# A change to a kernel

A Trainium2 kernel in Tile. Each change is traced through the code before it is run; then its result is given, and at the end why.

## The inputs

From the reference program:

~~~python
D_MODEL = 1024
BATCH = 1
SEQ = 256
DEPTH = 2
D_MIX = D_MODEL
D_FF = 2816
NSA_HEADS = 8
NSA_KV_GROUPS = 2
NSA_HEAD_DIM = 64
NSA_GROUP_SIZE = NSA_HEADS // NSA_KV_GROUPS
NSA_OUT = NSA_HEADS * NSA_HEAD_DIM
NSA_KV_DIM = NSA_KV_GROUPS * NSA_HEAD_DIM
CMP_BLOCK = 32
CMP_STRIDE = 16
SLC_BLOCK = 64
SLC_TOPK = 8
WINDOW = 512
Q_BLOCK = 128
POOL_WINDOWS = (2, 4, 8, 16)
POOL_GROUPS = 4
POOL_GROUP_DIM = 64
POOL_DIM = POOL_GROUPS * POOL_GROUP_DIM
GLA_HEADS = 4
GLA_KEY_DIM = 32
GLA_VAL_DIM = 64
GLA_GATE_RANK = 16
GLA_TAU = 16.0
GLA_CHUNK = 64
GLA_QK = GLA_HEADS * GLA_KEY_DIM
GLA_OUT = GLA_HEADS * GLA_VAL_DIM
IN_SPLITS = (NSA_OUT, NSA_KV_DIM, NSA_KV_DIM, NSA_KV_DIM, NSA_KV_DIM, NSA_KV_DIM, NSA_KV_DIM,
             3 * NSA_HEADS, POOL_DIM, GLA_QK, GLA_QK, GLA_OUT, GLA_GATE_RANK, GLA_OUT)
D_IN = NSA_OUT + 6 * NSA_KV_DIM + 3 * NSA_HEADS + POOL_DIM + 2 * GLA_QK + 2 * GLA_OUT + GLA_GATE_RANK
ALPHA = (2.0 * DEPTH) ** 0.25
LN_EPS = 1e-5
def setup_inputs(seed: int = 0) -> dict:
    key = jax.random.key(seed)
    ks = jax.random.split(key, 16)
    nrm = lambda k, shape, s: jax.random.normal(k, shape, jnp.float32) * s
    L = DEPTH
    return {
        "x": nrm(ks[0], (BATCH, SEQ, D_MODEL), 1.0),
        "ln_g": 1.0 + nrm(ks[1], (L, 3, D_MODEL), 0.05),
        "ln_b": nrm(ks[2], (L, 3, D_MODEL), 0.01),
        "ffn_wg": nrm(ks[3], (L, 2, D_MODEL, D_FF), D_MODEL ** -0.5),
        "ffn_wu": nrm(ks[4], (L, 2, D_MODEL, D_FF), D_MODEL ** -0.5),
        "ffn_wd": nrm(ks[5], (L, 2, D_FF, D_MODEL), BETA * D_FF ** -0.5),
        "w_in": nrm(ks[6], (L, D_MODEL, D_IN), D_MODEL ** -0.5),
        "w_out": nrm(ks[7], (L, D_MIX, D_MODEL), BETA * D_MIX ** -0.5),
        "cmp_pe": nrm(ks[8], (L, 2, CMP_BLOCK, NSA_HEAD_DIM), 0.1),
        "cmp_w1": nrm(ks[9], (L, 2, CMP_BLOCK * NSA_HEAD_DIM, NSA_HEAD_DIM), (CMP_BLOCK * NSA_HEAD_DIM) ** -0.5),
        "cmp_w2": nrm(ks[10], (L, 2, NSA_HEAD_DIM, NSA_HEAD_DIM), NSA_HEAD_DIM ** -0.5),
        "pool_w": nrm(ks[11], (L, POOL_GROUPS, POOL_GROUP_DIM, POOL_GROUP_DIM), POOL_GROUP_DIM ** -0.5),
        "pool_scale": 1.0 + nrm(ks[12], (L, POOL_DIM), 0.1),
        "gla_wa2": nrm(ks[13], (L, GLA_GATE_RANK, GLA_QK), GLA_GATE_RANK ** -0.5),
        "gla_ba": nrm(ks[14], (L, GLA_QK), 0.1),
        "gla_norm_g": 1.0 + nrm(ks[15], (L, GLA_OUT), 0.05),
    }
def setup_inputs(seed=0):
    import zlib
    import numpy as np
    out = dict(_drawn_inputs(seed))
    spreads = {}
    factors = {'cmp_pe': 5.413, 'gla_wa2': 3.987, 'gla_ba': 8.0, 'gla_norm_g': 7.548}
    for name, (base, spread) in spreads.items():
        noise = np.random.default_rng([zlib.crc32(name.encode()), seed]).standard_normal(out[name].shape)
        drawn = base * np.exp(spread * noise) if base else spread * noise
        out[name] = __import__('jax').numpy.asarray(drawn.astype(out[name].dtype))
    for name, factor in factors.items():
        out[name] = (out[name] * factor).astype(out[name].dtype)
    return out
~~~

## The kernel

This version passes the check below. Parts that the changes do not touch are left out, as marked.

~~~python
from contextlib import ExitStack
import numpy as np
import concourse.bass as bass
import concourse.tile as tile
from concourse import mybir
import concourse._compat as _compat
def _warn_once_fixed(msg, *args, **kwargs):
    pass
_compat.warn_once_per_call_stack = _warn_once_fixed
_compat.log.warn_once_per_call_stack = _warn_once_fixed
bass.log.warn_once_per_call_stack = _warn_once_fixed
F32 = mybir.dt.float32
F32R = mybir.dt.float32r
BF16 = mybir.dt.bfloat16
U8 = mybir.dt.uint8
AF = mybir.ActivationFunctionType
ALU = mybir.AluOpType
AX = mybir.AxisListType
L = 2
D = 1024
DFF = 2816
NCH = DFF // 256
ALPHA = (2.0 * L) ** 0.25
LN_EPS = 1e-5
RMS_EPS = 1e-6
BIG = 1e30
GELU_C = 0.7978845608028654
POOL_WINDOWS = (2, 4, 8, 16)
W3 = 296
PLAN = ("a2 T0 b2 S4 1 a3 5 b3 6 T2 d0 7 d1 3 4 2 S6 d2 1 5 T4 d3 6 a10 7 b10 3 4 2 "
        "S8 1 d4 5 T6 6 d5 T10 7 d6 3 4 2 d7 T8").split()
LAST = (10, 8, 9)
WARM = ((7, 512), (4, 128))
WIN_ORDER = (3, 0, 1, 2, 4)
ORDER = ("""
g0*4 k0*2 g0 k0 xa k0 xb g0 g1*4 k1 k0 g1 k1*3 q0 k1 g1 q0*3 v0 q0 v0 c a0 v0*2 q1 a0 v0 q1*2 c a0 v0 q1 v1 e0 a0 v1 q1 v1
a0 e0 v1 a0 a1 r1*2 a0 v1 r1 a1 r1 v1 a1 r0*2 a1 v1 r0 e1 a1 r0 a1 l0 p0 w0*2 a1 l0 p0 w0 a1 e1 w0 a1 l1 p1 w0 a1 l1 p1
w0 a1 w0*2 s free w1*8
""")
TAGS = {
    "b2": (("c0", "c1", "qm"), 4),
    "b1": (("zr", "sq", "pl", "c2", "gr", "kv"), 3),
    "b05": (("c3", "az", "mn", "gaT", "qt", "kt", "kq"), 6),
    "P": (("P",), 4),
    "pT": (("pT",), 3),
}
def build(ctx, tc, d):
    nc = tc.nc
    PE, ACT, DVE, POOL = nc.tensor, nc.scalar, nc.vector, nc.gpsimd
    cst = ctx.enter_context(tc.tile_pool(name="cst", bufs=1))
    wp = ctx.enter_context(tc.tile_pool(name="wp", bufs=1))
    act = ctx.enter_context(tc.tile_pool(name="act", bufs=1))
    mix = ctx.enter_context(tc.tile_pool(name="mix", bufs=2))
    psum = ctx.enter_context(tc.tile_pool(name="psum", bufs=2, space=bass.MemoryType.PSUM))
    X = []
    ident = cst.tile([128, 128], F32, name="ident")
    nc.scalar.dma_start(out=ident, in_=d["ident"])
    ACT.preload_act_table_set("silu_and_others")
    def load_x(t, h):
        if h == 0:
            X.append(act.tile([128, D], F32, name=f"x{t}"))
        s = slice(h * 512, (h + 1) * 512)
        nc.sync.dma_start(out=X[t][:, s], in_=d["x"][0, t * 128:(t + 1) * 128, s])
    def const(name, shape, dt=F32):
        c = cst.tile(shape, dt, name=name)
        nc.sync.dma_start(out=c, in_=d[name])
        return c
    cau = cst.tile([128, 256], F32, name="cau")
    POOL.memset(cau[:, 0:128], 0.0)
    glam = cst.tile([128, 128], U8, name="glam")
    K = {}
    def late_constants():
        for nm, shape in (("cmask", [128, 2, 16]), ("mask8", [128, 8]), ("hmask", [128, 4]),
                          ("band", [128, 4, 128]), ("bandp", [128, 2, 4, 16])):
            K[nm] = const(nm, shape)
        nc.sync.dma_start(out=cau[:, 128:256], in_=d["cau"])
        tl = mix.tile([128, 128], F32, name="glamf", tag="b2", bufs=4)
        nc.sync.dma_start(out=tl, in_=d["glam"])
        DVE.tensor_copy(out=glam, in_=tl)
    warmed = []
    last_pe = [None]
    def warm_up():
        for n, w in WARM[len(warmed):][:1]:
            warmed.append(bank("acc", 1) if not warmed else warmed[0])
            for i in range(n):
                last_pe[0] = PE.matmul(warmed[0][:, :w], zw[:, 0:128], zw[:, :w], start=True, stop=True)
    zw = mix.tile([128, 512], BF16, name="zw", tag="b2", bufs=4)
    DVE.memset(zw, 0.0)
    ones = cst.tile([128, 64], F32, name="ones")
    POOL.memset(ones, 1.0)
    mhalf = cst.tile([128, 4], F32, name="mhalf")
# ... lines 92 to 94 left out
    for t in range(2):
        vbd.append(cst.tile([128, 2, 2, 64], F32, name=f"vbd{t}"))
        a = cst.tile([128, 4, 128], F32, name=f"at{t}")
        POOL.memset(a, 0.0)
        ats.append(a)
    grep = cst.tile([128, 4, 2, 16], F32, name="grep")
    POOL.memset(grep, 0.0)
    units = []
    def halves(src, w):
        units.append(lambda: [split_half(a, w) for a in src])
    def gate_up(l, f, c, q):
        return [d["wgu"][l, f, c, 2 * q + h] for h in range(2)]
    def seven(l, f, c):
        b11, b12, b21, b22 = [], [], [], []
        def load(to, src, pool, name, tags, bufs):
            whole = cst.tile([128, 2, 1024], F32, name=name, tag=tags) if pool is cst and len(tags[0]) == 1 else None
            for i, (a, tag) in enumerate(zip(src, tags)):
                to.append(whole[:, i] if whole is not None else pool.tile([128, 1024], F32, name=name, tag=tag, bufs=bufs))
                last_dma[0] = nc.sync.dma_start(out=to[-1], in_=a)
        def less(a, b, to):
            for x, y, z in zip(a, b, to):
                DVE.tensor_sub(out=z, in0=x, in1=y)
        def parts(ts):
            return [split_tile(x, 1024) for x in ts]
        def f1():
            load(b11, gate_up(l, f, c, 0), cst, "fa", ("ksh", "ksl"), 1)
            return parts(b11)
        def f5():
            load(b12, gate_up(l, f, c + 1, 0), cst, "fb", "s_w1", 1)
            less(b12, b11, b11)
            return parts(b11)
        def f6():
            load(b22, gate_up(l, f, c + 1, 1), mix, "fc", ("pT", "pT"), 3)
            less(b22, b11, b11)
            return parts(b11)
        def f7():
            less(b22, b12, b12)
            return parts(b12)
        def f4():
            load(b21, gate_up(l, f, c, 1), wp, "raw", ("raw", "raw"), 4)
            less(b21, b11, b11)
            return parts(b11)
        return {"1": f1, "5": f5, "6": f6, "7": f7, "3": lambda: parts(b22), "4": f4, "2": lambda: parts(b21)}
    for l in range(L):
        def ffn_units(f):
            def down(c):
                if c >= 0:
                    halves([d["wd"][l, f, (2 * c + h) * 128:(2 * c + h + 1) * 128, :] for h in range(2)], 1024)
            for c, q in ((0, 0), (1, 0), (0, 1), (1, 1)) if (l, f) == (0, 0) else ((0, 0), (0, 1), (1, 0), (1, 1)):
                halves(gate_up(l, f, c, q), 1024)
            for x in PLAN:
                if x[0] == "S":
                    fs = seven(l, f, int(x[1:]))
                elif x[0] in "ab":
                    halves(gate_up(l, f, int(x[1:]), "ab".index(x[0])), 1024)
                elif x[0] == "d":
                    down(int(x[1:]))
                elif x[0] != "T":
                    units.append(fs[x])
            for c in LAST:
                down(c)
        ffn_units(0)
        for c in WIN_ORDER:
            for q in range(2):
                if c == 3:
                    halves([d["win3"][l, 2 * q + h] for h in range(2)], 2 * W3)
                else:
                    halves([d["win"][l, min(c, 3), 2 * q + h] for h in range(2)], 1024)
        for q in range(4):
            halves([d["wout"][l, (2 * q + h) * 128:(2 * q + h + 1) * 128, :] for h in range(2)], 1024)
        ffn_units(1)
    made = []
    last_dma = [None]
    def split_tiles():
        return (wp.tile([128, 1024], F32R, name="wh", bufs=8), wp.tile([128, 1024], F32R, name="wl", bufs=8))
    def split_tile(raw, w):
        wh, wl = split_tiles()
        ACT.activation(out=wh[:, :w], in_=raw[:, :w], func=AF.Copy)
        DVE.tensor_sub(out=wl[:, :w], in0=raw[:, :w], in1=wh[:, :w].bitcast(F32))
        return wh, wl
    def after(ins):
        return tc.issue_after(ins.ins) if ins else ExitStack()
    def split_half(src, w, parts=1, between=None, later=(None, None)):
        raw = wp.tile([128, 1024], F32, name="raw", bufs=4)
        wh, wl = split_tiles()
        for i in range(parts):
            s = slice(i * w // parts, (i + 1) * w // parts)
            if between or not i:
                p = s if between else slice(0, w)
                last_dma[0] = nc.sync.dma_start(out=raw[:, p], in_=src[:, p])
            if between:
                between[i]()
            hi, lo = later if i or not between else (None, None)
            with after(hi):
                ACT.activation(out=wh[:, s], in_=raw[:, s], func=AF.Copy)
            with after(lo):
                DVE.tensor_sub(out=wl[:, s], in0=raw[:, s], in1=wh[:, s].bitcast(F32))
        return wh, wl
    def split_weights(n):
        while len(made) < min(n, len(units)):
            made.append(units[len(made)]())
    pos = [0, 0]
    ahead = [1]
    def unit(t):
        u = pos[t]
        pos[t] += 1
        split_weights(u + 1 + ahead[0])
        return made[u]
    def both():
        u = unit(0)
        assert unit(1) is u
        return u
    pinned = [False]
    def pe(ins):
        if pinned[0]:
            tc.keep_in_program_order(ins)
        last_pe[0] = ins
    def mm3(ps, xh, xl, wh, wl, start, stop):
        pe(PE.matmul(ps, xh, wh, start=start, stop=False))
        pe(PE.matmul(ps, xh, wl, start=False, stop=False))
        pe(PE.matmul(ps, xl, wh, start=False, stop=stop))
    def split(hi, lo, src):
        h = ACT.activation(out=hi, in_=src, func=AF.Copy)
        return h, DVE.tensor_sub(out=lo, in0=src, in1=hi.bitcast(F32))
    class Bank:
        def __init__(self):
            self.first = None
        def mm(self, out, lhsT, rhs):
            if self.first is None:
                self.first = PE.matmul(out, lhsT, rhs, start=True, stop=False, skip_group_check=True)
                pe(self.first)
            else:
                with tc.issue_after(self.first.ins):
                    pe(PE.matmul(out, lhsT, rhs, start=False, stop=True, skip_group_check=True))
    def bank(kind, t):
        return psum.tile([128, 512], F32, name=f"{kind}{t}", bufs=2 if kind == "acc" else 1)
    def transposes(t, srcs, kind="tr"):
        p = bank(kind, t)
        for i, s in enumerate(srcs):
            pe(PE.transpose(p[:, i * 128:(i + 1) * 128], s, ident))
        return p
    XT = [None, None]
    x_parts = []
    def make_xT(t, qs=(0, 1), sums=None):
        if 0 in qs:
            XT[t] = (act.tile([128, 8, 128], F32R, name=f"xh{t}"), act.tile([128, 8, 128], F32R, name=f"xl{t}"))
        xh, xl = XT[t]
        for q in qs:
            p = transposes(t, [X[t][:, (4 * q + i) * 128:(4 * q + i + 1) * 128] for i in range(4)], ("tr", "acc")[q])
            x_parts.append(split(xh[:, 4 * q:4 * q + 4, :], xl[:, 4 * q:4 * q + 4, :], p.rearrange("p (a b) -> p a b", a=4)))
            if sums is not None:
                if (t, q) != (1, 1):
                    f = sums[t, q] = mix.tile([128, 512], F32, name=f"a{t}{q}", tag=("c40", "c41", "at011")[2 * t + q], bufs=1)
                    ACT.activation(out=f, in_=p, func=AF.Copy)
                else:
                    f = sums["s"] = mix.tile([128, 512], F32, name="s1", tag="vblk", bufs=1)
                    DVE.tensor_add(out=f, in0=p, in1=sums[1, 0])
    def make_sums(sums):
        s1, a11, a12, a21 = sums["s"], sums[0, 0], sums[0, 1], sums[1, 0]
        big = wp.tile([128, 2, 2, 4, 128], F32R, name="sb", tag="fb", bufs=1)
        def parts(f, i):
            tl = (mix.tile([128, 2, 4, 128], F32R, name=f"sa{i}", tag=("qs0", "qs1")[i], bufs=1) if i < 2
                  else big[:, i - 2])
            split(tl[:, 0], tl[:, 1], f.rearrange("p (a b) -> p a b", a=4))
            return tl[:, 0], tl[:, 1]
        first = parts(s1, 0)
        DVE.tensor_sub(out=s1, in0=s1, in1=a11)
        DVE.tensor_sub(out=a21, in0=a11, in1=a21)
        DVE.tensor_sub(out=a12, in0=a12, in1=s1)
        yield first
        yield parts(s1, 1)
        yield parts(a21, 2)
        yield parts(a12, 3)
    lnp = {}
    def ln_params(l, i):
        if (l, i) not in lnp:
            r = []
            for nm in ("ln_g", "ln_b"):
                tl = act.tile([128, D], F32, name="lnp_" + nm)
                src = d[nm][l, i]
                src = bass.AP(tensor=src.tensor, offset=src.offset, ap=[[0, 128], [1, D]])
                (nc.gpsimd if l + i else nc.sync).dma_start(out=tl, in_=src)
                r.append(tl)
            lnp[l, i] = r
        return lnp[l, i]
    def layer_norm(t, accs, l, i):
        g, b = ln_params(l, i)
        x = X[t]
        st = mix.tile([128, 2, 6], F32, name=f"st{t}", bufs=1)
        for h in range(2):
            s = slice(h * 512, (h + 1) * 512)
            DVE.scalar_tensor_tensor(out=x[:, s], in0=x[:, s], scalar=ALPHA, in1=accs[h], op0=ALU.mult, op1=ALU.add)
            DVE.bn_stats(out=st[:, h, :], in_=x[:, s])
        mv = mix.tile([128, 2], F32, name=f"mv{t}", bufs=1)
        DVE.bn_aggr(out=mv, in_=st)
        ve = mix.tile([128, 2], F32, name=f"ve{t}", bufs=1)
        DVE.tensor_scalar(out=ve[:, 0:1], in0=mv[:, 1:2], scalar1=LN_EPS, scalar2=None, op0=ALU.add)
        POOL.tensor_tensor(out=ve[:, 1:2], in0=ve[:, 0:1], in1=mhalf[:, 0:1], op=ALU.pow)
        for h in range(2):
            s = slice(h * 512, (h + 1) * 512)
            DVE.scalar_tensor_tensor(out=x[:, s], in0=x[:, s], scalar=mv[:, 0:1], in1=g[:, s], op0=ALU.subtract,
                                     op1=ALU.mult)
            DVE.scalar_tensor_tensor(out=x[:, s], in0=x[:, s], scalar=ve[:, 1:2], in1=b[:, s], op0=ALU.mult,
                                     op1=ALU.add)
            if (l, i) == (L - 1, 2):
                nc.sync.dma_start(out=d["out"][0, t * 128:(t + 1) * 128, s], in_=x[:, s])
    class Ffn:
        def __init__(self, l, i, sums):
            self.l, self.i, self.sums = l, i, sums
            self.ps, self.hh, self.h = {}, {}, {}
            self.accs = [[], []]
            self.cc = 0
            self.free = [("g", 0), ("g", 1), ("tr", 0), ("tr", 1)]
        def bank(self):
            which = self.free.pop(0)
            return which, bank(*which)
        def glu(self, t, c, q):
            u = unit(t)
            for h in range(2):
                self.quarter(t, c, q, h, u)
            if q:
                self.gate(t, c)
        def quarter(self, t, c, q, h, u):
            xh, xl = XT[t]
            if (q, h) == (0, 0):
                self.ps[t, c] = self.bank() if c else (None, bank("acc", t))
            which, ps = self.ps[t, c]
            wh, wl = u[h]
            for kk in range(2):
                k = 4 * q + 2 * h + kk
                s = slice(kk * 512, kk * 512 + 512)
                mm3(ps, xh[:, k, :], xl[:, k, :], wh[:, s], wl[:, s], k == 0, k == 7)
        def gate(self, t, c):
            which, ps = self.ps.pop((t, c))
            if c % 2 == 0:
                hh = cst.tile([128, 2, 256], F32, name=f"hh{t}", tag=("zA", "zB")[t])
                self.hh[t, c // 2] = [hh[:, 0], hh[:, 1]]
            with tc.high_priority():
                sg = act.tile([128, 256], F32, name="sg", bufs=2)
                ACT.activation(out=sg, in_=ps[:, 0:256], func=AF.Silu)
                DVE.scalar_tensor_tensor(out=self.hh[t, c // 2][c % 2], in0=sg, scalar=0.5, in1=ps[:, 256:512],
                                         op0=ALU.mult, op1=ALU.mult)
            if which:
                self.free.append(which)
        def product(self, ps, x, first=True):
            xh, xl = x
            u = both()
            for h in range(2):
                wh, wl = u[h]
                for kk in range(2):
                    k = 2 * h + kk
                    s = slice(kk * 512, kk * 512 + 512)
                    for n, (a, w) in enumerate(((xh, wh), (xh, wl), (xl, wh))):
                        pe(PE.matmul(ps, a[:, k, :], w[:, s], start=first and k == 0 and n == 0, stop=k == 3 and n == 2,
                                     skip_group_check=True))
        def plan(self):
            a = [[tuple(p[:, 4 * q:4 * q + 4] for p in XT[t]) for q in range(2)] for t in range(2)]
            left = {"1": a[0][0], "2": a[0][1], "4": a[1][1]}
            sums = make_sums(self.sums)
            def f32():
                self.cc += 1
                return mix.tile([128, 512], F32, name="cc", tag=("vblk", "cc", "c40", "at011", "c41")[self.cc % 5], bufs=1)
            def copy(b):
                r = f32()
                ACT.activation(out=r, in_=b, func=AF.Copy)
                return r
            for x in PLAN:
                if x[0] == "S":
                    c = int(x[1:])
                    (w1, b1), (w5, b5) = self.bank(), self.bank()
                    if not m0 and c == 8:
                        with tc.issue_after(last_dma[0].ins):
                            late_constants()
                            m0.append(Mix(0))
                            ln_params(0, 0)
                elif x[0] in "abTd":
                    for t in range(2):
                        if x[0] == "T":
                            self.h_T(t, int(x[1:]) // 2)
                        elif x[0] == "d":
                            self.down(t, int(x[1:]))
                        else:
                            self.glu(t, int(x[1:]), "ab".index(x[0]))
                    continue
                else:
                    if x in "5673" and x not in left:
                        left[x] = next(sums)
                    self.product(b1 if x in "1674" else b5, left[x], x in "152")
                with tc.high_priority():
                    if x == "1":
# ... lines 385 to 394 left out
                    elif x == "2":
                        DVE.tensor_add(out=c11, in0=b5, in1=c11)
                        self.gated(0, c, c11)
                        self.free.append(w5)
                    elif x == "4":
                        self.gated(1, c, b1, f32())
                        self.free.append(w1)
        def gated(self, t, c, x, to=None):
            if to is None:
                to = x
            ACT.activation(out=to[:, 0:256], in_=x[:, 0:256], func=AF.Silu)
            DVE.scalar_tensor_tensor(out=to[:, 0:256], in0=to[:, 0:256], scalar=0.5, in1=x[:, 256:512], op0=ALU.mult,
                                     op1=ALU.mult)
            self.hh.setdefault((t, c // 2), [None, None])[c % 2] = to
        def h_T(self, t, g):
# ... lines 410 to 412 left out
            n = 2 * len(src)
            which, p = self.bank()
            for i, x in enumerate(x[:, j * 128:(j + 1) * 128] for x in src for j in range(2)):
                pe(PE.transpose(p[:, i * 128:(i + 1) * 128], x, ident))
            with tc.high_priority():
                hi = mix.tile([128, 4, 128], F32R, name="hi", tag="P", bufs=4)
                lo = mix.tile([128, 4, 128], F32R, name="lo", tag="b2", bufs=4)
                split(hi[:, 0:n], lo[:, 0:n], p[:, 0:128 * n].rearrange("p (a b) -> p a b", a=n))
            self.h[t, g] = (hi, lo)
            self.free.append(which)
        def down(self, t, c):
            accs = self.accs[t]
            if c == 0:
                accs.extend([bank("acc", t), bank("acc", t)])
            u = unit(t)
            hi, lo = self.h[t, c // 2]
            order = [(kk, h) for kk in range(2) for h in range(2)]
            if c == LAST[-1]:
                order.sort(key=lambda o: o[1])
            for kk, h in order:
                wh, wl = u[kk]
                s = slice(h * 512, h * 512 + 512)
                k = 2 * (c % 2) + kk
                mm3(accs[h], hi[:, k, :], lo[:, k, :], wh[:, s], wl[:, s],
                    c == 0 and kk == 0, c == LAST[-1] and kk == 1)
        def middle(self):
            ahead[0] = 3
            pinned[0] = True
            self.plan()
            ahead[0] = 1
            pinned[0] = False
        def end(self, t, sums):
            for c in LAST:
                self.down(t, c)
            layer_norm(t, self.accs[t], self.l, self.i)
            if (self.l, self.i) != (L - 1, 2) and (t, self.i) != (1, 0):
                make_xT(t, sums=sums)
    def layer_small(l):
        s = {}
        q = nc.gpsimd if l else nc.sync
        def ld(nm, shape, src):
            tl = cst.tile(shape, F32, name="s_" + nm)
            q.dma_start(out=tl, in_=src)
            s[nm] = tl
        ld("wa2", [128, 128], d["wa2"][l])
        ld("cols", [128, 3], d["cols"][l])
        ng = d["gla_norm_g"][l]
        ld("ng", [128, 256], bass.AP(tensor=ng.tensor, offset=ng.offset, ap=[[0, 128], [1, 256]]))
        ld("pe", [128, 2, 8, 4], d["pe"][l])
        ld("w1", [128, 16, 128], d["w1"][l])
        ld("w2k", [128, 128], d["w2k"][l])
        ld("w2v", [128, 64], d["w2v"][l])
        ld("pw", [128, 2, 128], d["pw"][l])
        return s
    class Mix:
        def __init__(self, l):
            self.l = l
            self.sm = layer_small(l)
            self.t = [dict(), dict()]
            self.sums = {}
            self.zA = cst.tile([128, 8, 16, 4], F32, name="zA")
            self.zB = cst.tile([128, 8, 16, 4], F32, name="zB")
            self.ksh = cst.tile([128, 2, 2, 256], F32R, name="ksh")
            self.ksl = cst.tile([128, 2, 2, 256], F32R, name="ksl")
    def mt(t, name, shape, dt=F32):
        for tag, (names, n) in TAGS.items():
            if name in names:
                return mix.tile(shape, dt, name=f"{name}{t}", tag=tag, bufs=n)
        return mix.tile(shape, dt, name=f"{name}{t}", bufs=1)
    def win_mm(m, t, n, kind):
        xh, xl = XT[t]
        ps = bank(kind, t)
        for q in range(2):
            u = unit(t)
            for h in range(2):
                wh, wl = u[h]
                for kk in range(2):
                    k = 4 * q + 2 * h + kk
                    s = slice(kk * n, kk * n + n)
                    mm3(ps[:, :n], xh[:, k, :], xl[:, k, :], wh[:, s], wl[:, s], k == 0, k == 7)
                yield "last" if k == 7 else None
        return ps
    def chunk_gates(m, t):
        v, sm = m.t[t], m.sm
        ps = yield from win_mm(m, t, W3, "g")
        grs = v["grs"] = mt(t, "grs", [128, 256])
        c3 = mt(t, "c3", [128, 128])
        ACT.activation(out=c3, in_=ps[:, 168:296], func=AF.Copy)
        if t == 0:
            silu = ACT.activation(out=grs, in_=ps[:, 0:256], func=AF.Silu)
            with tc.issue_after(silu.ins):
                m.table = ACT.preload_act_table_set("natural_log_exp_and_others")
        else:
            gr = mt(t, "gr", [128, 256])
            ACT.activation(out=gr, in_=ps[:, 0:256], func=AF.Copy)
        eg = v["eg"] = mt(t, "eg", [128, 3, 4, 2])
        egf = eg.rearrange("p a b c -> p (a b c)")
        with tc.issue_after(m.table.ins):
            ACT.activation(out=egf, in_=c3[:, 104:128], func=AF.Exp, scale=-1.0)
        DVE.tensor_scalar(out=egf, in0=egf, scalar1=1.0, scalar2=None, op0=ALU.add)
        if t == 1:
            ACT.activation(out=grs, in_=gr, func=AF.Exp, scale=-1.0)
            DVE.tensor_scalar(out=grs, in0=grs, scalar1=1.0, scalar2=None, op0=ALU.add)
            DVE.reciprocal(out=grs, in_=grs)
            POOL.tensor_mul(out=grs, in0=grs, in1=gr)
        POOL.tensor_mul(out=grs, in0=grs, in1=sm["ng"])
        yield
        p = transposes(t, [c3])
        gaT = mt(t, "gaT", [128, 128])
        DVE.tensor_copy(out=gaT, in_=p[:, 0:128])
        yield
        zp = bank("tr", t)
        pe(PE.matmul(zp[:, 0:128], sm["wa2"], gaT, start=True, stop=True))
        az = mt(t, "az", [128, 128])
        mn = mt(t, "mn", [128, 128])
        ba = sm["cols"][:, 0:1]
        ACT.activation(out=az, in_=zp[:, 0:128], func=AF.Abs, bias=ba)
        DVE.tensor_scalar(out=mn, in0=zp[:, 0:128], scalar1=ba, scalar2=0.0, op0=ALU.add, op1=ALU.min)
        ACT.activation(out=az, in_=az, func=AF.Exp, scale=-1.0)
        ACT.activation(out=az, in_=az, func=AF.Ln, bias=1.0)
        DVE.tensor_sub(out=mn, in0=mn, in1=az)
        bc = mt(t, "bc", [128, 128])
        for c in range(2):
            s = slice(c * 64, c * 64 + 64)
            DVE.tensor_tensor_scan(out=bc[:, s], data0=ones, data1=mn[:, s], initial=0.0, op0=ALU.mult, op1=ALU.add)
        bl = mt(t, "bl", [128, 2])
        DVE.tensor_scalar(out=bl, in0=bc[:, 63:128:64], scalar1=1.0 / 16, scalar2=None, op0=ALU.mult)
        eb = v["eb"] = mt(t, "eb", [128, 128])
        enb = v["enb"] = mt(t, "enb", [128, 128])
        ekh = v["ekh"] = mt(t, "ekh", [128, 128])
        ACT.activation(out=eb, in_=bc, func=AF.Exp, scale=1.0 / 16)
        ACT.activation(out=enb, in_=bc, func=AF.Exp, scale=-1.0 / 16)
        for c in range(2):
            s = slice(c * 64, c * 64 + 64)
            ACT.activation(out=ekh[:, s], in_=bc[:, s], func=AF.Exp, scale=-1.0 / 16, bias=bl[:, c:c + 1])
    def chunk_keys(m, t):
        sm = m.sm
        ps = yield from win_mm(m, t, 512, "acc")
        c0 = mt(t, "c0", [128, 4, 2, 64])
        ACT.activation(out=c0, in_=ps[:, 0:256].rearrange("p (a d) -> p a d", a=4)[:, :, None, :].to_broadcast([128, 4, 2, 64]),
                       func=AF.Copy)
        kv = mt(t, "kv", [128, 256])
        ACT.activation(out=kv, in_=ps[:, 256:512], func=AF.Copy)
        yield
        p = transposes(t, [c0[:, i].rearrange("p a d -> p (a d)") for i in range(4)])
        p2 = transposes(t, [kv[:, 0:128], kv[:, 128:256]], "acc")[:, 0:256].rearrange("p (a b) -> p a b", a=2)
        pk = p.rearrange("p (b g c) -> p g b c", b=2, g=2)
        ts = slice(t * 128, (t + 1) * 128)
# ... lines 561 to 571 left out
    def compress(m):
        sm = m.sm
        hp = bank("tr", 1)
        for ab, z in ((0, m.zA), (1, m.zB)):
            for pp in range(8):
                pe(PE.matmul(hp[:, 0:60], sm["w1"][:, ab * 8 + pp, :], z[:, pp, ab:ab + 15, :].rearrange("p a b -> p (a b)"),
                             start=(ab == 0 and pp == 0), stop=(ab == 1 and pp == 7)))
        xg = mt("", "xg", [128, 2, 15])
        for kv in range(2):
# ... lines 581 to 590 left out
        DVE.tensor_copy(out=grep[:, :, :, 0:15], in_=gs[:, None, :, :].to_broadcast([128, 4, 2, 15]))
        yield
        kp = bank("acc", 1)
        gflat = grep.rearrange("p a b c -> p (a b c)")
        pe(PE.matmul(kp[:, 0:128], sm["w2k"], gflat, start=True, stop=True))
        pe(PE.matmul(kp[:, 128:192], gflat, sm["w2v"], start=True, stop=True))
        kcb = m.kcb = mt("", "kcb", [128, 2, 2, 16], F32R)
        split(kcb[:, :, 0], kcb[:, :, 1], kp[:, 0:32].rearrange("p (a b) -> p a b", a=2))
# ... lines 599 to 601 left out
    def chunk_values(m, t):
        v, l = m.t[t], m.l
        eb, enb, ekh = v["eb"], v["enb"], v["ekh"]
        ps = yield from win_mm(m, t, 512, "acc")
        ACT.activation(out=vbd[t], in_=ps[:, 0:256].rearrange("p (b g c) -> p b g c", b=2, g=2), func=AF.Copy)
        c2 = mt(t, "c2", [128, 256])
        DVE.tensor_copy(out=c2, in_=ps[:, 256:512])
        yield
        p = transposes(1 - t, [c2[:, 0:128], c2[:, 128:256]])
        gqT, gkT = p[:, 0:128], p[:, 128:256]
# ... lines 612 to 621 left out
        qm2 = qm.rearrange("p c h q -> p c (h q)")
        yield
        a1 = bank("tr", 1 - t)
        bk = Bank()
        bk.mm(a1[:, 0:256], kt, qm2[:, 0, :])
        bk.mm(a1[:, 256:512], kq, qm2[:, 1, :])
        at = ats[t]
        for c in range(2):
            s = slice(c * 64, c * 64 + 64)
            DVE.copy_predicated(out=at[:, :, s], mask=glam[:, None, s].to_broadcast([128, 4, 64]),
                                data=a1[:, c * 256:(c + 1) * 256].rearrange("p (a b) -> p a b", a=4))
        if t == 0:
            kh0 = m.kh0 = mt(t, "kh0", [128, 128])
            DVE.tensor_scalar(out=kh0[:, 0:64], in0=kq[:, 0:64], scalar1=eb[:, 127:128], scalar2=None, op0=ALU.mult)
            DVE.tensor_mul(out=kh0[:, 64:128], in0=gkT[:, 64:128], in1=ekh[:, 64:128])
        else:
            kh0 = m.kh0
            kh1 = mt(t, "kh1", [128, 128])
            DVE.tensor_scalar(out=kh1, in0=kh0, scalar1=eb[:, 63:64], scalar2=None, op0=ALU.mult)
            yield
            a3 = bank("tr", 1 - t)
            pe(PE.matmul(a3[:, 0:256], kh0, qm2[:, 0, :], start=True, stop=True))
            pe(PE.matmul(a3[:, 256:512], kh1, qm2[:, 1, :], start=True, stop=True))
            at01 = v["at01"] = mt(t, "at01", [128, 4, 128])
            for c in range(2):
                ACT.activation(out=at01[:, :, c * 64:(c + 1) * 64],
                               in_=a3[:, c * 256:(c + 1) * 256].rearrange("p (a b) -> p a b", a=4), func=AF.Copy)
    def chunk_queries(m, t):
        v = m.t[t]
        ps = yield from win_mm(m, t, 512, "g")
        qs = v["qs"] = mt(t, "qs", [128, 8, 128], F32R)
        ps8 = ps.rearrange("p (a d) -> p a d", a=8)
        for q in range(2):
            c1 = mt(t, "c1", [128, 4, 2, 64])
            ACT.activation(out=c1, in_=ps8[:, 4 * q:4 * q + 4, None, :].to_broadcast([128, 4, 2, 64]), func=AF.Copy)
            if q == 0:
                c10 = c1
                continue
            yield
        for q, c1 in enumerate((c10, c1)):
            p = transposes(t, [c1[:, i].rearrange("p a d -> p (a d)") for i in range(4)], ("tr", "acc")[q])
            p4 = p.rearrange("p (a b) -> p a b", a=4)
            o = qs[:, 4 * q:4 * q + 4, :]
            ACT.activation(out=o, in_=p4, func=AF.Copy, scale=-0.125)
            DVE.scalar_tensor_tensor(out=o[64:128], in0=p4[64:128], scalar=-0.125, in1=o[64:128].bitcast(F32), op0=ALU.mult,
                                     op1=ALU.subtract)
    def chunk_rest(m, t):
        v = m.t[t]
        ps = yield from win_mm(m, t, 512, "g")
        c4 = v["c4"] = mt(t, "c4", [128, 512])
        ACT.activation(out=c4, in_=ps, func=AF.Copy)
    def cat_tiles(m, t):
        v = m.t[t]
        if "cat" not in v:
            v["cat"] = (act.tile([128, 8, 128], F32R, name=f"ch{t}", tag=f"xh{t}"),
                        act.tile([128, 8, 128], F32R, name=f"cl{t}", tag=f"xl{t}"))
        return v["cat"]
    def attention(m, t):
        v = m.t[t]
        qs, eg = v["qs"], v["eg"]
        cf = mt(t, "cf", [128, 4, 2, 2])
        sums = mt(t, "sums", [128, 4, 2, 2])
        mx = mt(t, "mx", [128, 4, 2, 2])
        if t == 0:
            items = [(j, (0, 1)) for j in range(4)]
            nk = 128
        else:
            items = [(j, (g,)) for j in range(4) for g in range(2)]
            nk = 256
        ng = 512 // nk
        P = {}
        def softmax(i):
            j, gs = items[i]
            gsl = slice(gs[0], gs[-1] + 1)
            sc = bank(("acc", "g")[i % 2], t)
            sc3 = sc.rearrange("p (a b) -> p a b", a=ng)
            bk = Bank()
            for n, g in enumerate(gs):
                for kk in (m.ksh, m.ksl):
                    bk.mm(sc3[:, 2 * n:2 * n + 2, :], qs[:, 2 * j + g, :], kk[:, g, :, 0:nk])
            pj = P[i] = mt(t, "P", [128, ng, nk])
            cfv = cf[:, j, gsl, :].rearrange("p a b -> p (a b)")
# ... lines 704 to 714 left out
        PT = {}
        def transpose_p(i):
            pj = P.pop(i).rearrange("p a b -> p (a b)")
            p = transposes(t, [pj[:, k * 128:(k + 1) * 128] for k in range(4)])
            j, gs = items[i]
            if j % 2 == 0:
                PT[j // 2, gs[0]] = mt(t, "pT", [128, 4, 2, 128])
            ACT.activation(out=PT[j // 2, gs[0]][:, :, j % 2, :], in_=p.rearrange("p (a b) -> p a b", a=4), func=AF.Copy)
        def values(i):
            j, gs = items[i]
            if j % 2 == 0 or gs[-1] == 0:
                return
            if not op:
                op.append(bank("acc", t))
            jj = j // 2
            pts = (PT[jj, 0], PT.pop((jj, 0))) if t == 0 else (PT.pop((jj, 0)), PT.pop((jj, 1)))
            for br in range(2):
                for k in range(t + 1):
                    for g in range(2):
                        n = (g * 2 + br) if t == 0 else (br * 2 + k)
                        bks[g].mm(op[0][g * 64:(g + 1) * 64, jj * 256:(jj + 1) * 256], vbd[k][:, br, g, :],
                                  pts[g][:, n].rearrange("p a b -> p (a b)"))
        n = len(items)
        softmax(0)
        softmax(1)
        yield
        for i in range(n):
            transpose_p(i)
            if i + 2 < n:
                softmax(i + 2)
            if i and i < n - 1:
                values(i - 1)
            yield
        values(n - 1)
        yield
        for j in range(4):
            with tc.issue_after(bks[0].first.ins):
                bks[1].mm(op[0][:, j * 128:(j + 1) * 128], m.vblk[:, 2 * j:2 * j + 2, :].rearrange("p a b -> p (a b)"),
                          v["pcT"])
        cth, ctl = cat_tiles(m, t)
        split(cth[:, 0:4, :], ctl[:, 0:4, :], op[0].rearrange("p (a b) -> p a b", a=4))
    def compressed(m, t):
        v = m.t[t]
        qs, eg = v["qs"], v["eg"]
        kcb = m.kcb
        sc = bank("tr", 1 - t)
        bk = Bank()
        for h in range(8):
            bk.mm(sc[:, h * 32:(h + 1) * 32], qs[:, h, :], kcb[:, h % 2].rearrange("p a b -> p (a b)"))
        sc4 = sc[:, 0:256].rearrange("p (a k b) -> p a k b", a=8, k=2)
        pc = v["pc"] = mt(t, "pc", [128, 8, 16])
        m8 = mt(t, "m8", [128, 8])
        DVE.tensor_tensor(out=pc, in0=sc4[:, :, 0, :], in1=K["cmask"][:, t, None, :].to_broadcast([128, 8, 16]),
                          op=ALU.add)
        DVE.tensor_tensor(out=pc, in0=pc, in1=sc4[:, :, 1, :], op=ALU.add)
        DVE.tensor_reduce(out=m8, in_=pc, axis=AX.X, op=ALU.min)
        DVE.tensor_scalar(out=m8, in0=m8, scalar1=BIG / 10, scalar2=None, op0=ALU.min)
        DVE.tensor_tensor(out=pc, in0=pc, in1=m8[:, :, None].to_broadcast([128, 8, 16]), op=ALU.subtract)
        ACT.activation(out=pc, in_=pc, func=AF.Exp, scale=-1.0)
# ... lines 774 to 777 left out
        DVE.tensor_tensor(out=pc, in0=pc, in1=m8[:, :, None].to_broadcast([128, 8, 16]), op=ALU.mult)
        yield
        p = transposes(1 - t, [v["pc"].rearrange("p a b -> p (a b)")])
        pcT = v["pcT"] = mt(t, "pcT", [128, 128])
        DVE.tensor_copy(out=pcT, in_=p[:, 0:128])
    def gla_out(m, t):
        v = m.t[t]
        at, c4 = ats[t], v["c4"]
        cth, ctl = cat_tiles(m, t)
        ob = bank("tr", 0)
        if t == 0:
            for h in range(4):
                pe(PE.matmul(ob[:, h * 64:(h + 1) * 64], at[:, h, :], c4[:, h * 64:(h + 1) * 64], start=True, stop=True))
        else:
            c40 = m.t[0]["c4"]
            bk = Bank()
# ... lines 794 to 806 left out
        DVE.tensor_mul(out=sqf, in0=sqf, in1=v["grs"])
        yield
        p = transposes(0, [sqf[:, 0:128], sqf[:, 128:256]])
        split(cth[:, 6:8, :], ctl[:, 6:8, :], p[:, 0:256].rearrange("p (a b) -> p a b", a=2))
    def pooling(m, t):
        v, sm = m.t[t], m.sm
        c4 = v["c4"]
        cth, ctl = cat_tiles(m, t)
        pb = bank("g", 0)
        bks = [Bank(), Bank()]
        for pr in range(2):
            for s in range(2):
                g = 2 * pr + s
                us = slice(256 + g * 64, 256 + (g + 1) * 64)
                o = pb[s * 64:(s + 1) * 64, pr * 128:(pr + 1) * 128]
                bks[s].mm(o, c4[:, us], K["band"][:, g, :])
            for s in range(2):
                g = 2 * pr + s
                us = slice(256 + g * 64, 256 + (g + 1) * 64)
                o = pb[s * 64:(s + 1) * 64, pr * 128:pr * 128 + 16]
                bks[s].mm(o, m.t[0]["c4"][:, us], K["bandp"][:, t, g, :])
        pl = mt(t, "pl", [128, 2, 128])
        DVE.tensor_copy(out=pl, in_=pb[:, 0:256].rearrange("p (a b) -> p a b", a=2))
        yield
        yp = bank("g", 0)
        for pr in range(2):
            pe(PE.matmul(yp[:, pr * 128:(pr + 1) * 128], sm["pw"][:, pr, :], pl[:, pr, :], start=True, stop=True))
        for pr in range(2):
            sc_ = sm["cols"][:, 1 + pr:2 + pr]
            s = yp[:, pr * 128:(pr + 1) * 128]
            ACT.activation(out=cth[:, 4 + pr, :], in_=s, func=AF.Copy, scale=sc_)
            DVE.scalar_tensor_tensor(out=ctl[:, 4 + pr, :], in0=s, scalar=sc_, in1=cth[:, 4 + pr, :].bitcast(F32),
                                     op0=ALU.mult, op1=ALU.subtract)
    def wout(m, t):
        cth, ctl = cat_tiles(m, t)
        accs = [bank("acc", t), bank("acc", t)]
        for q in range(4):
            u = unit(t)
            order = [(kk, h) for kk in range(2) for h in range(2)]
            if q == 3:
                order.sort(key=lambda o: o[1])
            for n, (kk, h) in enumerate(order):
                k = 2 * q + kk
                wh, wl = u[kk]
                s = slice(h * 512, h * 512 + 512)
                mm3(accs[h], cth[:, k, :], ctl[:, k, :], wh[:, s], wl[:, s], k == 0, k == 7)
                if n % 2 and (q, n) != (3, 3):
                    yield
        layer_norm(t, accs, m.l, 1)
        make_xT(t, sums=m.sums)
    def run(g, n=None):
        k = 0
        while n is None or k < n:
            if next(g, "end") == "end":
                return
            k += 1
    def ffn(l, i, sums, after):
        f = Ffn(l, i, sums)
        if (l, i) == (0, 0):
            warm_up()
            load_x(0, 0)
            make_xT(0, (0,), sums)
            with tc.issue_after(last_pe[0].ins):
                warm_up()
            pinned[0] = True
            w = [gate_up(0, 0, c, 0) for c in range(2)]
            first = [split_half(w[0][0], 1024, 2, (lambda: None, lambda: load_x(1, 0)), x_parts[0])]
            made.append(first)
            ahead[0] = 0
            u = both()
            f.quarter(0, 0, 0, 0, u)
            make_xT(1, (0,), sums)
            first.append(split_half(w[0][1], 1024, 2, later=x_parts[1]))
            made.append([split_half(w[1][0], 1024)])
            load_x(0, 1)
# ... lines 882 to 896 left out
            f.glu(1, 0, 1)
        else:
            f.glu(0, 0, 0)
            f.glu(0, 0, 1)
# ... lines 901 to 912 left out
    for l in range(L):
        ffn(l, 0, sums, None)
        m = m0[0] if l == 0 else Mix(l)
        parts = {"c": compress(m)}
        for t in range(2):
            for nm, f in (("g", chunk_gates), ("k", chunk_keys), ("q", chunk_queries), ("v", chunk_values), ("r", chunk_rest),
                          ("a", attention), ("e", compressed), ("p", pooling), ("l", gla_out), ("w", wout)):
                parts[f"{nm}{t}"] = f(m, t)
        pinned[0] = True
        late = set("ceapl")
        for op in ORDER.split():
# ... lines 924 to 926 left out
            elif op == "s":
                with tc.issue_after(m.last_exp.ins):
                    ACT.preload_act_table_set("silu_and_others")
            elif op == "free":
                pinned[0] = False
            else:
                for _ in range(int(n[0]) if n else 1):
                    with tc.high_priority() if op in late or op[0] in late else ExitStack():
                        last = next(parts[op], None)
                    if last:
                        late.add(op)
                        with tc.high_priority():
# ... lines 939 to 944 left out
def _layout(inp):
# ... lines 946 to 972 left out
    a["pe"] = c(np.repeat(pe, 2, axis=4))
    w1 = f["cmp_w1"].reshape(L, 2, 16, 128, 64)
    a["w1"] = c(w1.transpose(0, 3, 2, 1, 4).reshape(L, 128, 16, 128))
    w2 = f["cmp_w2"]
    dt = w2.dtype
# ... lines 978 to 1008 left out
def kernel(**inputs):
# ... lines 1010 to 1013 left out
    for name, a in _layout(inputs).items():
        arrays["in_" + name] = a
        d[name] = nc.dram_tensor("in_" + name, a.shape, mybir.dt.from_np(a.dtype), kind="ExternalInput").ap()
    d["out"] = nc.dram_tensor("out_0_dram", (1, 256, D), F32, kind="ExternalOutput").ap()
# ... lines 1018 to 1023 left out
~~~

## The check

Each version is built for the chip and then run in the instruction-level simulator with its race detector on. The run must end, and the outputs must be finite and agree with the reference within bounds. A version can fail by a data race, a semaphore race, a deadlock, NaN or inf, wrong values, a read of memory that it has not written, or a refusal by the build. The simulator fills memory that was never written with NaN and refuses most reads of bytes that still belong to an earlier tile. Tile gives a tile its slot at its first write; tiles of one tag take their slots in the order in which the code first writes them, while other ready work may be reordered; a deadlock over slots is found when the kernel is built. The race detector takes semaphore waits and drains, with what follows from them, as order. Queue order serves between TensorE's matmuls and transposes, except in the row-tile case below; on another engine it does not order a compute instruction's write after an earlier compute instruction's read, whatever the distance. It also counts as data races, when nothing orders them, two engines on one PSUM bank and 32-partition quadrant, reads included; two matmuls from different row tiles of one tiling mode into one bank and quadrant; and two Pool instructions in which different Q7 cores both read or both write the same 16 partitions, the cores being counted from each operand's start partition. A wait on an engine's compute instruction covers its earlier compute instructions. Most reads of SBUF or PSUM bytes last written under another tensor's name are refused, padding included.

## Change 1, to the kernel above

~~~diff
--- before.py
+++ after.py
@@ -32,10 +32,11 @@
 LAST = (10, 8, 9)
 WARM = ((7, 512), (4, 128))
 WIN_ORDER = (3, 0, 1, 2, 4)
+WOUT_ORDER = (2, 3, 0, 1)
 ORDER = ("""
-g0*4 k0*2 g0 k0 xa k0 xb g0 g1*4 k1 k0 g1 k1*3 q0 k1 g1 q0*3 v0 q0 v0 c a0 v0*2 q1 a0 v0 q1*2 c a0 v0 q1 v1 e0 a0 v1 q1 v1
-a0 e0 v1 a0 a1 r1*2 a0 v1 r1 a1 r1 v1 a1 r0*2 a1 v1 r0 e1 a1 r0 a1 l0 p0 w0*2 a1 l0 p0 w0 a1 e1 w0 a1 l1 p1 w0 a1 l1 p1
-w0 a1 w0*2 s free w1*8
+g0*4 k0*2 g0 k0 xa k0 xb g0 g1*4 k1 k0 g1 k1*3 q0 k1 g1 q0*3 v0 q0 v0 c a0 v0*2 q1*2
+a0 v0 q1*2 c v0 v1 a0 q1 v1*2 e0 v1 a0 r0*2 a0 e0 r0*2 a0 v1 a1 p0 r1 l0 p0 r1 a1 r1 a1 l0 r1 a1 w0 a1 v1 w0 a1 v1 w0
+a1 l1 p1 w0 a1 e1 p1 w0 a1 l1 w0 e1 w0 a1 s w0 free w1*8
 """)
 TAGS = {
     "b2": (("c0", "c1", "qm"), 4),
@@ -160,7 +161,7 @@
                     halves([d["win3"][l, 2 * q + h] for h in range(2)], 2 * W3)
                 else:
                     halves([d["win"][l, min(c, 3), 2 * q + h] for h in range(2)], 1024)
-        for q in range(4):
+        for q in WOUT_ORDER:
             halves([d["wout"][l, (2 * q + h) * 128:(2 * q + h + 1) * 128, :] for h in range(2)], 1024)
         ffn_units(1)
     made = []
@@ -521,7 +522,7 @@
         gaT = mt(t, "gaT", [128, 128])
         DVE.tensor_copy(out=gaT, in_=p[:, 0:128])
         yield
-        zp = bank("tr", t)
+        zp = bank(("acc", "tr")[t], 0)
         pe(PE.matmul(zp[:, 0:128], sm["wa2"], gaT, start=True, stop=True))
         az = mt(t, "az", [128, 128])
         mn = mt(t, "mn", [128, 128])
@@ -746,7 +747,6 @@
                 values(i - 1)
             yield
         values(n - 1)
-        yield
         for j in range(4):
             with tc.issue_after(bks[0].first.ins):
                 bks[1].mm(op[0][:, j * 128:(j + 1) * 128], m.vblk[:, 2 * j:2 * j + 2, :].rearrange("p a b -> p (a b)"),
@@ -840,17 +840,18 @@
     def wout(m, t):
         cth, ctl = cat_tiles(m, t)
         accs = [bank("acc", t), bank("acc", t)]
-        for q in range(4):
+        for q in WOUT_ORDER:
             u = unit(t)
+            first, last = q == WOUT_ORDER[0], q == WOUT_ORDER[-1]
             order = [(kk, h) for kk in range(2) for h in range(2)]
-            if q == 3:
+            if last:
                 order.sort(key=lambda o: o[1])
             for n, (kk, h) in enumerate(order):
                 k = 2 * q + kk
                 wh, wl = u[kk]
                 s = slice(h * 512, h * 512 + 512)
-                mm3(accs[h], cth[:, k, :], ctl[:, k, :], wh[:, s], wl[:, s], k == 0, k == 7)
-                if n % 2 and (q, n) != (3, 3):
+                mm3(accs[h], cth[:, k, :], ctl[:, k, :], wh[:, s], wl[:, s], first and kk == 0, last and kk == 1)
+                if n % 2 and (last, n) != (True, 3):
                     yield
         layer_norm(t, accs, m.l, 1)
         make_xT(t, sums=m.sums)
~~~

### Trace

1. The diff, hunk by hunk.
   - `WOUT_ORDER = (2, 3, 0, 1)` is new. `ORDER` is rewritten after `v0*2`, which alters how the generators interleave and so the lifetimes of the PSUM tags `acc0/1` (2 slots each), `g0/1` and `tr0/1` (1 slot each).
   - The `wout` weight units are emitted in `WOUT_ORDER` (tags `raw`, `wh`, `wl`).
   - `zp` in `chunk_gates` moves from `tr{t}` to `acc0` for t=0 and `tr0` for t=1.
   - `attention` loses its `yield` after `values(n - 1)`.
   - `wout` walks q in `WOUT_ORDER`, with new `first`/`last` flags for start and stop.

2. Weight order and accumulation in `wout`. The units come as q = 2, 3, 0, 1, and `wout` consumes them in the same order, so `u[kk]` still holds rows (2q+kk)*128 and k = 2q+kk matches.
   - First trip, q=2: the order is (0,0),(0,1),(1,0),(1,1). Both `accs[h]` get `start` at kk=0 only, with k=4; kk=1 accumulates.
   - Middle trips, q=3 and q=0: no start and no stop.
   - Last trip, q=1: sorted by h, `stop` falls at kk=1 for each h.
   - `mm3` gives start to its first matmul only, so each bank has one start. The yields number 2+2+2+1 = 7, so 8 calls finish it. Closed.

3. `zp` for t=0. It takes `acc0`, while `k0` holds one `acc0` slot during its own chunk. The tag has `bufs=2 if kind == "acc"`, so the second slot serves. At the last `g0`, `k0` has made four calls. `zp` is read by `az` and `mn` in the same call. For t=1, `tr0` is read and released in one call too. Closed.

4. Calls per generator. `win_mm` yields four times, the fourth being `"last"`. Lines 939 to 944, after `if last:`, are left out. The old counts reveal their effect: t=1 `chunk_values` has 4+1+1+1 = 7 yields and needs 8 steps, but the old ORDER gives 7 tokens, so one extra step must follow `last`. The new counts are:
   - q1: 2+2+1 = 5, as before. v0: 6, as before. v1: 1+2+1+1+1+1 = 7, as before.
   - r0: 2+2 = 4. r1: 4. w0: 8. e0, e1, p0, p1, l0, l1 and c: 2 each.
   - a0: 6 = 1 + n(4) yields + the end, one fewer than the old 7, matching the removed yield. a1: 10 = 1 + 8 + the end, against 11.
   
   No generator is left unfinished by these counts. Closed.

5. Are inputs written before they are read? `a0`'s sixth call reads `pcT`, which the second `e0` writes; the stretch is `a0 e0 r0*2 a0`, so the write comes first. `a1`'s tenth call follows the second `e1`. `w0` starts after both `p0`, both `l0` and the sixth `a0`, so `cth[:, 0:8]` is complete. `l1` needs `at01`, which the seventh `v1` writes just before the third ORDER line. Closed.

6. Weight slots, 8 `wh` tiles = 4 units, numbered from the mixer's start (g 0-1, k 2-3, q 4-5, v 6-7, r 8-9, w 10-13). `ahead[0]` is set to 1 at the end of `middle`. At the third `v0` call unit 8 is made, needing unit 4's slot, which `q1` still reads; PE reads unit 8 only at `r0`, after `q1`. At the third `r0` call unit 10 needs unit 6, already read by `v1`. The last `w0` unit makes 14, needing unit 10 read by `w1`, and 14 is used only afterwards. Closed.

7. PSUM tags with one slot, t=0. `r0` holds `g0` over `r0*2 a0 e0 r0*2`. The `a0` inside is call 5: i=3, `transpose_p(3)` on `tr0`, and `i + 2 < n` is false, so no softmax. `a0`'s use of `g0` for `softmax(3)` came at call 3, before `r0`. `p0` takes `g0` after `r0` ends. Does `op` clash on `acc0`? It opens at call 4 and closes at call 6, with no other `acc0` request between. Closed.

8. The same for t=1. The new stretch is `v1 a1 p0 r1 l0 p0 r1 a1 r1 a1 l0 r1 a1`.
   - `a1` call 1: `softmax(0)` on `acc1` and `softmax(1)` on `g1`, then the yield.
   - `r1` call 1: `ps = yield from win_mm(m, t, 512, "g")` does `ps = bank(kind, t)`, so it takes `g1` and writes k = 0, 1.
   - `r1` call 2 writes k = 2, 3.
   - `a1` call 2: i=0, `transpose_p(0)` on `tr1`; `softmax(2)` has 2 % 2 = 0, so `acc1`.
   - `r1` call 3 writes k = 4, 5. The bank is still open.
   - `a1` call 3: i=1, `softmax(3)`, and `sc = bank(("acc", "g")[i % 2], t)` with i=3 gives `g1`.
   - `l0`, then `r1` call 4 writes k = 6, 7 into the first `g1` tile; only after it does `ACT.activation(out=c4, in_=ps, func=AF.Copy)` read that tile.

9. Can `softmax(3)` get another slot? `bufs=2 if kind == "acc" else 1` gives `g1` exactly one. Its first matmul must wait until the `r1` tile is released, and that release waits for the k = 6, 7 matmuls and the copy to `c4`.

10. Can PE issue the k = 6, 7 matmuls first? `pinned[0] = True` is set before the ORDER loop and `free` comes only near its end. Both `mm3` and `Bank.mm` go through `pe`, which calls `tc.keep_in_program_order(ins)`. The `softmax(3)` matmuls are traced before `r1` call 4, so on PE they stay ahead. The cycle is: `softmax(3)` waits for the `g1` slot, the slot waits for k = 6, 7, and those wait behind `softmax(3)`. No unprinted line supplies another slot. The extra step after `last` cannot help, since `last` arises only at `r1` call 4.

11. Did the old ORDER have this? It ran `a1 r1*2 a0 v1 r1 a1 r1 v1 a1`: the `a1` inside the open `r1` is call 2, using `acc1`; call 3 falls after `r1` call 4. So the conflict is new.

12. Other t=1 holds. `op` takes `acc1` at `a1` call 6, leaving one `acc1` slot for `softmax(6)`. `v1`'s calls 6 and 7 use `tr0`, `l1` and `e1` use `tr0` in whole calls, and `w0` uses both `acc0` slots when `acc0` is otherwise free. No second fault.

13. Weighing: the arithmetic of `wout`, the moved `zp` and the data order close. The `g1` cycle of steps 8 to 10 holds on every schedule, because PE order is pinned and the tag has one slot. It would be met while the slots are being assigned, before any value is computed. The forecast is a deadlock over PSUM slots found when the kernel is built.

Verdict before the run: it deadlocks (chance of passing: 4 in 100).

### Result

The version deadlocked.

~~~text
DeadlockException: Deadlock detected!
Tile s_cols_6049 (needed by I-6050, InstDMACopy from kernel.py::456) is waiting for a slot of tag 's_cols' (without tag= or offset=, a tile's tag is its name) of pool 'cst' (bufs=1); all of that tag's slots are held by s_cols_1196.
Tile s_pw_6061 (needed by I-6062, InstDMACopy from kernel.py::456) is waiting for a slot of tag 's_pw' (without tag= or offset=, a tile's tag is its name) of pool 'cst' (bufs=1); all of that tag's slots are held by s_pw_1208.
Tile lnp_ln_g_4418 (needed by I-4419, InstDMACopy from kernel.py::277) is waiting for a slot of tag 'lnp_ln_g' (without tag= or offset=, a tile's tag is its name) of pool 'act' (bufs=1); all of that tag's slots are held by lnp_ln_g_2859.
Tile lnp_ln_b_4420 (needed by I-4421, InstDMACopy from kernel.py::277) is waiting for a slot of tag 'lnp_ln_b' (without tag= or offset=, a tile's tag is its name) of pool 'act' (bufs=1); all of that tag's slots are held by lnp_ln_b_2861.
Tile fa_3155 (needed by I-3156, InstDMACopy from kernel.py::114) is waiting for a slot of tag 'ksh' of pool 'cst' (bufs=1); all of that tag's slots are held by ksh_1212.
Tile fa_3157 (needed by I-3158, InstDMACopy from kernel.py::114) is waiting for a slot of tag 'ksl' of pool 'cst' (bufs=1); all of that tag's slots are held by ksl_1213.
Tile fb_3611 (needed by I-3612, InstDMACopy from kernel.py::114) is waiting for a slot of tag 's_w1' of pool 'cst' (bufs=1); all of that tag's slots are held by fb_3223.
Tile g1_2550 (needed by I-2551, InstMatmult from kernel.py::225) is waiting for a slot of tag 'g1' (without tag= or offset=, a tile's tag is its name) of pool 'psum' (bufs=1); all of that tag's slots are held by g1_2486.
Tile wh_2788 (needed by I-2791, InstActivation from kernel.py::190) is waiting for a slot of tag 'wh' (without tag= or offset=, a tile's tag is its name) of pool 'wp' (bufs=8); all of that tag's slots are held by wh_2373, wh_2401, wh_2407, wh_2594, wh_2600, wh_2675, wh_2681, wh_2782.
[cut]
~~~

## Trying a fix

Steps 8 to 10 already found this fault. `g1_2550` is the tile of `softmax(3)`, its first matmul I-2551; the only `g1` slot is held by `g1_2486`, the `r1` tile. The printed `s_cols`, `lnp`, `fa`, `fb` and `wh` waits are later work; the message is cut. A repair must finish `r1` before `a1` call 3.

~~~diff
--- before.py
+++ after.py
@@ -36,5 +36,5 @@
 ORDER = ("""
 g0*4 k0*2 g0 k0 xa k0 xb g0 g1*4 k1 k0 g1 k1*3 q0 k1 g1 q0*3 v0 q0 v0 c a0 v0*2 q1*2
-a0 v0 q1*2 c v0 v1 a0 q1 v1*2 e0 v1 a0 r0*2 a0 e0 r0*2 a0 v1 a1 p0 r1 l0 p0 r1 a1 r1 a1 l0 r1 a1 w0 a1 v1 w0 a1 v1 w0
+a0 v0 q1*2 c v0 v1 a0 q1 v1*2 e0 v1 a0 r0*2 a0 e0 r0*2 a0 v1 a1 p0 r1 l0 p0 r1 a1 r1 l0 r1 a1*2 w0 a1 v1 w0 a1 v1 w0
 a1 l1 p1 w0 a1 e1 p1 w0 a1 l1 w0 e1 w0 a1 s w0 free w1*8
 """)
~~~

Only `a1` call 2, on `tr1` and `acc1`, now falls inside the open `r1`; `softmax(3)` asks for `g1` after the copy to `c4`. All counts stay, `a1` at ten and `r1` at four, and every later token keeps its place. `l0` uses `tr0` alone. The remaining risk is a second fault that the deadlock hid, such as one in left-out lines around `last_exp` or a race in the new interleaving; the printed slot counts show none. Chance of passing: 85 in 100.

The patched version passed the check.

The pass confirms that closing `r1` before `softmax(3)` frees `g1`; the patched version was not run on a chip. The patch cures the fault for the check, giving up the overlap of `a1` call 3 with `r1`. The try's "must finish `r1` before `a1` call 3" is too strong: another free tag for that tile in `chunk_rest`, such as `acc0`, would also break the cycle. `zp` and `WOUT_ORDER` passed with the rest, not alone.

## Why change 1 failed

The deciding rule comes from the code: `bufs=2 if kind == "acc" else 1` gives `g1` one slot, and `pinned[0] = True` sends each matmul through `tc.keep_in_program_order(ins)`. A matmul thus cannot wait for a slot whose release needs matmuls queued behind it. Before the change, `a1`'s third call came after `r1`'s fourth.

On a chip. The build stops while the instructions are being ordered, so no program exists and nothing reaches a chip.

The trace in hindsight. Steps 8 to 10 decided it and hold: the open `r1` tile, the single `g1` slot, the pinned PE order.

Step 4's call counts, and the try's placing of the copy to `c4` before `softmax(3)`, rest on an extra step after `last` in lines 939 to 944, which are left out. The old token counts imply that step, but it is an inference.

Step 10's remark on `last` concerns a step in left-out lines, but its timing follows from the printed `yield "last" if k == 7 else None`. The deadlock settled nothing about steps 2, 3 or 6. The patched version keeps the weight order, the moved `zp` and the unit order they describe, and its pass agrees with them, though no run tested any of them alone.

To carry over. When a change reorders generators that share PSUM tags under pinned PE order, check for each tag that no pinned matmul asks for a slot while every slot is held by a tile whose release needs a matmul traced later.
